# A change to a kernel

A Trainium2 kernel in Tile. Each change is traced through the code before it is run; then its result is given, and at the end why.

## The inputs

From the reference program:

~~~python
D_MODEL = 1024
BATCH = 1
SEQ = 512
DEPTH = 1
D_MIX = D_MODEL
N_MIXERS = 4
GROUP_W = D_MIX // N_MIXERS
HEAD_DIM = 64
N_HEADS_G = GROUP_W // HEAD_DIM
SSD_STATE = 128
SSD_CONV = 4
SSD_CHUNK = 128
RWKV_DECAY_LORA = 32
RWKV_A_LORA = 32
RWKV_GATE_LORA = 64
RWKV_GN_EPS = 64e-5
GLA_DK = GROUP_W // 2
GLA_HEAD_K = GLA_DK // N_HEADS_G
GLA_GATE_LORA = 16
GLA_GATE_TAU = 16.0
GLA_CHUNK = 64
MLSTM_CONV = 4
MLSTM_CHUNK = 64
N_EXPERTS = 32
TOP_K = 4
D_EXPERT = D_MODEL
SWIGLU_LIMIT = 7.0
SWIGLU_ALPHA = 1.702
EXPERT_BLOCK = 128
PLE_DIM = 256
DEEPNORM_ALPHA = (2 * DEPTH) ** 0.25
DEEPNORM_BETA = (8 * DEPTH) ** -0.25
LN_EPS = 1e-5
NORM_EPS = 1e-5
SSD_SPLITS = (GROUP_W, GROUP_W, SSD_STATE, SSD_STATE, N_HEADS_G)
RWKV_SPLITS = (GROUP_W, GROUP_W, GROUP_W, RWKV_DECAY_LORA, RWKV_A_LORA, RWKV_GATE_LORA)
GLA_SPLITS = (GLA_DK, GLA_DK, GROUP_W, GLA_GATE_LORA, GROUP_W)
MLSTM_SPLITS = (GROUP_W, GROUP_W, GROUP_W, N_HEADS_G, N_HEADS_G, GROUP_W)
~~~

The reference program's inputs, by name, type and shape:

~~~text
x: float32 [1, 512, 1024]
p: float32 [1, 1, 512, 256]
w_in: float32 [1, 1024, 3484]
w_out: float32 [1, 1024, 1024]
ln1_g: float32 [1, 1024]
ln1_b: float32 [1, 1024]
ssd_conv_w: float32 [1, 4, 512]
ssd_conv_b: float32 [1, 512]
ssd_a_log: float32 [1, 4]
ssd_dt_bias: float32 [1, 4]
ssd_d: float32 [1, 4]
ssd_norm_g: float32 [1, 256]
rwkv_mu: float32 [1, 896]
rwkv_w0: float32 [1, 256]
rwkv_w_up: float32 [1, 32, 256]
rwkv_a0: float32 [1, 256]
rwkv_a_up: float32 [1, 32, 256]
rwkv_g_up: float32 [1, 64, 256]
rwkv_k_k: float32 [1, 256]
rwkv_k_a: float32 [1, 256]
rwkv_r_k: float32 [1, 4, 64]
rwkv_ln_g: float32 [1, 256]
rwkv_ln_b: float32 [1, 256]
gla_gate_up: float32 [1, 16, 128]
gla_gate_b: float32 [1, 128]
gla_norm_g: float32 [1, 256]
mlstm_conv_w: float32 [1, 4, 512]
mlstm_conv_b: float32 [1, 512]
mlstm_i_b: float32 [1, 4]
mlstm_f_b: float32 [1, 4]
mlstm_norm_g: float32 [1, 256]
router_w: float32 [1, 1024, 32]
router_b: float32 [1, 32]
exp_w_gu: float32 [1, 32, 1024, 2048]
exp_b_gu: float32 [1, 32, 2048]
exp_w_down: float32 [1, 32, 1024, 1024]
exp_b_down: float32 [1, 32, 1024]
ple_gate_w: float32 [1, 1024, 1024]
ple_proj: float32 [1, 256, 1024]
ln2_g: float32 [1, 1024]
ln2_b: float32 [1, 1024]
~~~

## The kernel

This version passes the check below. Parts that the changes do not touch are left out, as marked.

~~~python
import math
from contextlib import ExitStack
import concourse.bass as bass
import concourse.tile as tile
from concourse import mybir
from concourse._compat import with_exitstack
F32 = mybir.dt.float32
F32R = mybir.dt.float32r
BF = mybir.dt.bfloat16
I32 = mybir.dt.int32
U32 = mybir.dt.uint32
AF = mybir.ActivationFunctionType
ALU = mybir.AluOpType
PSUM = bass.MemoryType.PSUM
DRAM = bass.MemoryType.DRAM
ALPHA = 2.0 ** 0.25
T = 512
D = 1024
E = 32
NT = 4
KT = 8
C0 = math.exp(-0.5)
SLOTS = {"rb": 14, "xh": 8, "wr": 2, "wh": 2, "wl": 2, "zb": 4, "zc": 7, "yy": 2, "rc": 4, "rd": 6, "mc": 5, "md": 4}
BANKS = {"r": 2, "o": 1, "p": 2, "m": 3}
RING2 = 8
RING3, XG, AB = 8, 2, 2
CAP = 96
NS = CAP // 32
OPT = {"conv": ("sx0",), "lnt": ("vv","va","aa","va"), "lov": ("zb",), "pl": (0,5,8,13,16,21), "pt": (), "em": 20, "wk": 6, "ml": 0, "hold": 0, "gm": (0,), "pe": 0, "order": "SABZDIgvLqmoM", "wm": (10,8,0), "bn": (), "ad": (), "rb": (2,0,3), "pf": {(0,1):15}, "ex": 4, "xq": 1, "aq": 1,  "ap": 2, "t1": (8,8), "pa": 1,  "op": ((2,1),(0,))}
EMPTY = 4096.0
BLOCKS = ["lora", "rk0", "rk1", "rr0", "rr1", "rv0", "rv1", "small", "sx0", "sx1", "sB", "sC",
          "mq0", "mq1", "mk0", "mk1", "gq", "gk"]
BI = {n: i for i, n in enumerate(BLOCKS)}
GROUPS = ["sz", "go", "mv", "gv", "mo"]
GI = {n: i for i, n in enumerate(GROUPS)}
PV = {}
def _pv(name, n):
    PV[name] = (sum(w for _, w in PV.values()), n)
# ... lines 39 to 41 left out
NPV = sum(w for _, w in PV.values())
@with_exitstack
def tile_hybrid_trunk(ctx: ExitStack, tc: tile.TileContext, A, out, dbg=None):
    nc = tc.nc
    v, s, g, pe, sy = nc.vector, nc.scalar, nc.gpsimd, nc.tensor, nc.sync
    const = ctx.enter_context(tc.tile_pool(name="const", bufs=1))
    dram = ctx.enter_context(tc.tile_pool(name="dram", bufs=1, space=DRAM))
    ident = const.tile([128, 128], F32, name="ident")
# ... lines 50 to 52 left out
    ones = const.tile([128, 128], F32, name="ones")
    v.memset(ones, 1.0)
    tri = const.tile([128, 128], F32, name="tri")
    g.affine_select(out=tri, in_=ones, compare_op=ALU.is_ge, fill=0.0, base=0,
                    pattern=[[1, 128]], channel_multiplier=-1)
    x1d = dram.tile([T, D], F32, name="x1d")
    accd = dram.tile([T, D], F32, name="accd")
    ovt = dram.tile([128, E + 2], F32, name="ovt")
    ove = dram.tile([128, 1], I32, name="ove")
    R = {
        "rankm": const.tile([128, NT, E], F32, name="rankm"),
        "aux": const.tile([128, NT, E, 5], BF, name="aux"),
        "cnt": const.tile([128, E], F32, name="cnt"),
        "biasd": dram.tile([96, 3 * D], BF, name="biasd"),
        "sel": const.tile([96, E], BF, name="sel"),
        "iota": const.tile([128, 128], BF, name="iota"), "iota3": const.tile([128, NS, 4, 32], BF, name="iota3"),
        "row": const.tile([128, 1], F32, name="row"), "auxi": const.tile([128, NT, 2], BF, name="auxi"), "mx": const.tile([128, NT, 8], F32, name="mx"), "oh": const.tile([128, NT, 4, E], BF, name="oh"),
    }
    rbp = ctx.enter_context(tc.tile_pool(name="rbp", bufs=1, side="right"))
# ... lines 72 to 76 left out
def _rsqrt(nc, pool, y, x, scale, eps, name):
    v = nc.vector
    z, a = pool.tile(y.shape, F32, name=name + "z"), pool.tile(y.shape, F32, name=name + "a")
# ... lines 80 to 95 left out
def mixers(tc, nc, A, rbp, dram, mix, ctx, ident, ones, tri, x1d, accd, R, dbg):
    v, s, g, pe, sy = nc.vector, nc.scalar, nc.gpsimd, nc.tensor, nc.sync
    mp = mix.enter_context(tc.tile_pool(name="mp", bufs=1))
    wk = mix.enter_context(tc.tile_pool(name="wk", bufs=1))
    wq = mix.enter_context(tc.tile_pool(name="wq", bufs=1))
    early = ExitStack()
    wrp = ctx.enter_context(tc.tile_pool(name="wrp", bufs=1, side="right"))
    wz = early.enter_context(tc.tile_pool(name="wz", bufs=1, side="right"))
    pg = mix.enter_context(tc.tile_pool(name="pg", bufs=1, space=PSUM))
    def tl(tag, shape, name, dtype=F32):
        return {"rb": rbp, "zb": wz, "zc": wz, "rd": wz, "wr": wrp, "yy": wq, "rc": wq, "mc": wq}.get(tag, wk).tile(shape, dtype, name=name, tag=tag, bufs=SLOTS[tag])
    def ps(tag, name):
        return pg.tile([128, 512], F32, name=name, tag=tag, bufs=BANKS[tag])
    def mm(o, l, r, start=True, stop=True, **kw):
        pe.matmul(o, l, r, start=start, stop=stop, **kw)
    def flat(t):
        return t.rearrange("p a b -> p (a b)")
    W2 = [128, 2, 512]
    def split(src, shape, name, hi="wh", lo="wl", raw="wr"):
        w = tl(raw, shape, name)
        sy.dma_start(w, src)
        wh, wl = tl(hi, shape, name + "h", F32R), tl(lo, shape, name + "l", F32R)
        s.activation(wh, w, AF.Copy)
        (v if (raw if raw == "zb" else name[:2]) in OPT["lov"] else g).tensor_sub(wl, w, wh.bitcast(F32))
        return wh, wl
    def wsplit(i):
        return split(A["wA"][i], [128, KT, 128], "w")
    def warm(n):
        p = ps("m", "warm")
        for _ in range(n):
            mm(p, wt[:, 0:128], wt)
    wt = mp.tile([128, 512], BF, name="wt")
# ... lines 128 to 132 left out
    pv = mp.tile([128, NPV], F32, name="pv")
    tv = mp.tile([128, 16], F32, name="tv")
    up = mp.tile([128, 256], F32, name="up")
    gup = mp.tile([128, 128], F32, name="gup")
    gv = mp.tile([128, 4, 256], F32, name="gv")
    for t_, n in ((pv, "pv"), (tv, "tv"), (up, "up")):
        nc.scalar.dma_start(t_, A[n])
    nc.scalar.dma_start(gup[96:112], A["gup"])
    nc.scalar.dma_start(flat(gv), A["gv"].to_broadcast([128, 1024]))
    def P(name, i=0, t=pv):
        o, n = PV[name]
        assert i < n
        return t[:, o + i:o + i + 1]
    omu = mp.tile([128, 7], F32, name="omu")
    v.tensor_scalar(omu, pv[:, 0:7], -1.0, 1.0, op0=ALU.mult, op1=ALU.add)
    pvh = mp.tile([128, NPV], F32, name="pvh")
    v.tensor_scalar(pvh, pv, 0.5, None, op0=ALU.mult)
    H = lambda name, i=0: P(name, i, pvh)
    kb = mp.tile([128, 2], F32, name="kb")
# ... lines 152 to 160 left out
    m64 = mp.tile([128, 2, 64], F32, name="m64")
    g.memset(m64, 1.0)
    for q in range(2):
        r = slice(64 * q, 64 * q + 64)
        for i in range(2):
            g.affine_select(out=m64[r, i], in_=m64[r, i], compare_op=ALU.is_ge, fill=0.0, base=-i,
                            pattern=[[1, 64]], channel_multiplier=-1)
    mbd = mp.tile([128, 128], F32, name="mbd")
    g.tensor_copy(mbd, tri)
    g.memset(mbd[0:64, 64:128], 0.0)
    def proj(name):
        i = BI[name]
        wh, wl = w0 if i == 0 else wsplit(i)
        p = ps("p", "pj")
        n = 0
        for a, b in ((wh, xh), (wl, xh), (wh, xl)):
            for k in range(KT):
                if i == 0 and n in (2, 4, 6):
                    warm(OPT["wm"][1])
                mm(p, a[:, k], b[k // 2][:, k % 2], start=(n == 0), stop=(n == 3 * KT - 1))
                n += 1
        return p
    def projt(name):
        i = GI[name]
        w = [split(A["wT"][i, h], [128, 4, 256], "w") for h in range(2)]
        for c in range(NT):
            tk = slice(128 * c, 128 * c + 128)
            p = ps("p", "pt")
            n = 0
            for a, b in ((0, xh), (1, xh), (0, xl)):
                for k in range(KT):
                    mm(p[:, 0:256], b[k // 2][:, k % 2, tk], w[k // 4][a][:, k % 4], start=(n == 0), stop=(n == 3 * KT - 1))
                    n += 1
            yield p[:, 0:256]
    Y = {}
    def finish_tm(name, k, i, y, tag, pt="m"):
        if k // 2 not in Y:
            Y[k // 2] = (tl(tag, W2, name + "h", F32R), tl(tag, W2, name + "l", F32R))
        yh, yl = Y[k // 2]
        tk = slice(128 * i, 128 * i + 128)
        p = ps(pt, "yT")
        for j in range(2):
            pe.transpose(p[:, 128 * j:128 * j + 128], y[:, 128 * j:128 * j + 128], ident)
        pp_ = p[:, 0:256].rearrange("p (j t) -> p j t", j=2)
        s.activation(yh[:, :, tk], pp_, AF.Copy)
        R["done"] = v.tensor_sub(yl[:, :, tk], pp_, yh[:, :, tk].bitcast(F32)).ins
        if dbg is not None and name in dbg:
            sy.dma_start(dbg[name][128 * i:128 * i + 128], y)
    def rsqrt(y, x, scale, eps, name):
        _rsqrt(nc, mp, y, x, scale, eps, name)
    def shift_mix(p, i, dst):
        s.activation(dst, p, AF.Copy, scale=omu[:, i:i + 1])
        v.scalar_tensor_tensor(dst[:, 1:], p[:, :511], P("mu", i), dst[:, 1:], op0=ALU.mult, op1=ALU.add)
    HP = [(j, p, slice(64 * p, 64 * p + 64)) for j in range(2) for p in range(2)]
    def rwkv():
# ... lines 216 to 221 left out
        for j in range(2):
            c = slice(128 * j, 128 * j + 128)
            p = ps("r", "zw")
            mm(p, up[0:32, c], lo[0:32])
            s.activation(sgw[:, j], p, AF.Tanh, scale=0.5, bias=H("w0", j))
            p = ps("r", "za")
            mm(p, up[32:64, c], lo[32:64])
            s.activation(aa[:, j], p, AF.Tanh, scale=0.5, bias=H("a0", j))
            p = ps("r", "zg")
            mm(p, up[64:128, c], lo[64:128])
            s.activation(gg[:, j], p, AF.Copy)
        rk_ = tl("rb", W2, "rk")
        for j in range(2):
# ... lines 235 to 239 left out
        cs = tl("zb", W2, "cs")
        v.tensor_tensor_scan(flat(cs), flat(ris), flat(sgw), 0.0, op0=ALU.mult, op1=ALU.add)
        v.tensor_sub(sgw, cs, sgw)
        ep, em, eex = tl("rb", W2, "ep"), tl("rb", W2, "em"), sgw
        s.activation(ep, cs, AF.Exp, scale=-C0 / 2)
        s.activation(em, cs, AF.Exp, scale=C0 / 2)
        s.activation(eex, sgw, AF.Exp, scale=-C0 / 2)
# ... lines 247 to 253 left out
        s.activation(rn, rn, AF.Exp, scale=-0.5, bias=kb[:, 0:1])
# ... lines 255 to 260 left out
        AR = [tl("rb", [128, 8, 2, 64], f"AR{j}") for j in range(2)]
        KB = [tl("rb", [128, 8, 2, 64], f"KB{j}") for j in range(2)]
# ... lines 263 to 267 left out
        pend = mp.tile([128, 2, 8, 1], F32, name="pend")
# ... lines 269 to 272 left out
        G = [tl("rb", [128, 2, 4, 2, 64], f"G{i}") for i in range(NT)]
        gd = dram.tile([2, NT, 2, 4, 32, 32], F32, name="gd")
# ... lines 275 to 314 left out
        td = [dram.tile([2, 2, 32, 512], F32, name=f"td{n}") for n in range(2)]
        for t_, src in zip(td, (Tx, Tn)):
            sy.dma_start(t_.rearrange("q d b n -> (q d b) n"), flat(src))
        AQ = tl("rb", [128, 32, 32], "AQ")
# ... lines 319 to 338 left out
        SS = mp.tile([128, 2, 2, 2, 64], F32, name="SS", tag="SS")
        g.memset(SS, 0.0)
        SP = mp.tile([128, 2, 64], F32, name="SP")
        def turned(c):
            tk = slice(64 * c, 64 * c + 64)
            KT_, VU = tl("rd", [128, 256], "KT"), tl("rd", [128, 4, 64], "VU")
            p_ = ps("o", "kT")
            for j in range(2):
                pe.transpose(p_[:, 128 * j:128 * j + 128], KB[j][:, c].rearrange("p a b -> p (a b)"), ident)
                pe.transpose(p_[0:64, 256 + 128 * j:384 + 128 * j], rv_[:, j, tk], ident)
            s.activation(KT_, p_[:, 0:256], AF.Copy)
            s.activation(VU[0:64].rearrange("p a b -> p (a b)"), p_[0:64, 256:512], AF.Copy)
            return KT_, VU
        ahead = turned(0)
        for c in range(8):
            i, cc = c // 2, c % 2
            S0, S1 = SS[:, c % 2], SS[:, (c + 1) % 2]
            KT_, VU = ahead
            if c < 7:
                ahead = turned(c + 1)
            W = tl("rd", [128, 4, 64], "W")
# ... lines 360 to 392 left out
            mu = mp.tile([128, 3, 4], F32, name=f"rmu{i}")
# ... lines 394 to 432 left out
    Z = {}
    q8 = lambda n: mp.tile([128, NT, 8], F32, name=n)
    q4 = lambda n: mp.tile([128, NT, 4], F32, name=n)
    def bc4(ap):
        return ap[:, None].to_broadcast([128, NT, 4])
    def group(name, fn, tag="zb"):
        t_ = Z[name] = tl(tag, [128, NT, 256], "z_" + name)
        for i, p in enumerate(projt(name)):
            if fn == "value":
                s.activation(t_[:, i], p, AF.Copy)
            else:
                s.activation(t_[:, i], p, AF.Tanh, scale=0.5)
            if fn == "silu":
                v.scalar_tensor_tensor(t_[:, i], t_[:, i], 1.0, p, op0=ALU.add, op1=ALU.mult)
    def small():
# ... lines 448 to 451 left out
        for i in range(NT):
            pe.transpose(p[:, 128 * i:128 * i + 128], sm[:, 128 * i:128 * i + 128], ident)
        v.tensor_copy(flat(smt), p)
        sx_, se, z1, z2, po = q8("spx"), q8("spe"), q8("spz"), q8("spz2"), q8("spp")
        v.tensor_tensor(sx_[:, :, 0:4], smt[:, :, 0:4], bc4(tv[:, 0:4]), op=ALU.add)
        v.scalar_tensor_tensor(sx_[:, :, 4:8], smt[:, :, 64:68], -1.0, bc4(tv[:, 8:12]), op0=ALU.mult, op1=ALU.subtract)
        ipre = q4("ipre")
        v.tensor_tensor(ipre, smt[:, :, 32:36], bc4(tv[:, 12:16]), op=ALU.add)
        v.scalar_tensor_tensor(se, sx_, -1.0, sx_, op0=ALU.mult, op1=ALU.min)
        s.activation(se, se, AF.Exp)
        v.tensor_scalar(z1, se, 2.0, None, op0=ALU.add)
        v.reciprocal(z1, z1)
# ... lines 464 to 471 left out
        Z["sp"], Z["ipre"] = sx_, ipre
        ris64 = tl("mc", [128, 512], "ris64")
        g.memset(ris64, 1.0)
        g.memset(ris64.rearrange("p (c t) -> p c t", t=64)[:, :, 0:1], 0.0)
        p = ps("m", "gz")
        mm(p, gup[96:112], sm[96:112])
        la, ge, eq = (tl("zc", [128, 512], n) for n in ("la", "ge", "eq"))
        s.activation(ge, p, AF.Abs, bias=P("ggb"))
        s.activation(ge, ge, AF.Exp, scale=-1.0)
        s.activation(ge, ge, AF.Ln, bias=kb[:, 1:2])
        v.tensor_scalar(la, p, P("ggb"), 0.0, op0=ALU.add, op1=ALU.min)
        v.tensor_sub(la, la, ge)
        v.tensor_tensor_scan(ge, ris64, la, 0.0, op0=ALU.mult, op1=ALU.add)
        s.activation(eq, ge, AF.Exp, scale=1.0 / 16)
        s.activation(ge, ge, AF.Exp, scale=-1.0 / 16)
        Z["la"], Z["ge"], Z["eq"] = la, ge, eq
    def wide(src, name, tag="mc"):
        t = tl(tag, [128, NT, 4, 32], name)
        g.memset(t, 0.0)
        v.tensor_copy(t[:, :, :, 0], src)
        return t.rearrange("p i h c -> p i (h c)")
    def rows_of(src, name, pt, tag):
        w = wide(src, name + "w", tag)
        p = ps(pt, name)
        for c in range(NT):
            pe.transpose(p[:, 128 * c:128 * c + 128], w[:, c], ident)
        return p
    def cols_of(rows, name, pt):
        p = ps(pt, name)
        for c in range(NT):
            pe.transpose(p[:, 128 * c:128 * c + 128], rows[:, 128 * c:128 * c + 128], ident)
        return p.rearrange("p (i h c) -> p i h c", i=NT, h=4)[:, :, :, 0]
    h64_ = lambda t: t.rearrange("p (h d) -> p h d", d=64)
    def ssd():
        sp = Z["sp"]
        xs, Bf, Cf = Z["xs"], Z["Bf"], Z["Cf"]
        sA, adt = mp.tile([128, 4], F32, name="sA"), q4("adt")
        s.activation(sA, tv[:, 4:8], AF.Exp)
        v.scalar_tensor_tensor(adt, sp[:, :, 0:4], -1.0, bc4(sA), op0=ALU.mult, op1=ALU.mult)
        p = ps("m", "acum")
        mm(p[:, 0:16], tri, flat(adt))
        mm(p[:, 16:32], ones, flat(adt))
        ac = mp.tile([128, 2, NT, 4], F32, name="ac")
        v.tensor_copy(ac.rearrange("p i a b -> p (i a b)"), p[:, 0:32])
        nac, dst_, etot, eac = q4("nac"), q4("dst"), q4("etot"), q4("eac")
        v.tensor_scalar(nac, ac[:, 0], -1.0, None, op0=ALU.mult)
        v.tensor_sub(dst_, ac[:, 1], ac[:, 0])
        s.activation(dst_, dst_, AF.Exp)
        s.activation(etot, ac[:, 1], AF.Exp)
        s.activation(eac, ac[:, 0], AF.Exp)
        aw = wide(adt, "adtw")
        p = ps("m", "acr")
        for c in range(NT):
            mm(p[:, 128 * c:128 * c + 128], aw[:, c], tri)
        acr = tl("mc", [128, 512], "acr")
        v.tensor_copy(acr, p)
        prev = mp.tile([128, 2, 4, 64], F32, name="prev")
        for c in range(NT):
            tk = slice(128 * c, 128 * c + 128)
            Lm = tl("mc", [128, 4, 128], "Lm")
            for h in range(4):
                g.partition_broadcast(Lm[:, h], acr[32 * h:32 * h + 1, tk])
                v.tensor_scalar(Lm[:, h], Lm[:, h], nac[:, c, h:h + 1], 0.0, op0=ALU.add, op1=ALU.min)
            s.activation(Lm, Lm, AF.Exp)
            p = ps("m", "G")
            mm(p[:, 0:128], Bf[:, tk], Cf[:, tk])
            pe.transpose(p[:, 128:256], Bf[:, tk], ident)
            for j in range(2):
                pe.transpose(p[:, 256 + 128 * j:384 + 128 * j], xs[j][:, tk], ident)
            Gm = tl("md", [128, 2, 128], "Gm")
            v.tensor_mul(Gm[:, 0], p[:, 0:128], tri)
            s.activation(Gm[:, 1], p[:, 128:256], AF.Copy)
            v.tensor_tensor(Lm, Lm, Gm[:, 0:1].to_broadcast([128, 4, 128]), op=ALU.mult)
            xc, xd = tl("md", [128, 4, 64], "xc"), tl("mc", [128, 2, 256], "xd")
            v.tensor_tensor(xc, h64_(p[:, 256:512]), sp[:, c, 0:4, None].to_broadcast([128, 4, 64]), op=ALU.mult)
            v.tensor_mul(xd[:, 0], p[:, 256:512], gv[:, 0])
            py = ps("m", "y")
            for h in range(4):
                mm(py[:, 64 * h:64 * h + 64], Lm[:, h], xc[:, h])
            if c:
                mm(py[:, 256:512], Cf[:, tk], flat(prev[:, c % 2]))
            if c < NT - 1:
                g.tensor_tensor(h64_(xd[:, 1]), xc, dst_[:, c, :, None].to_broadcast([128, 4, 64]), op=ALU.mult)
                p = ps("m", "st")
                mm(p[:, 0:256], Gm[:, 1], xd[:, 1])
                nx = prev[:, (c + 1) % 2]
                if c:
                    v.tensor_tensor(nx, prev[:, c % 2], etot[:, c, :, None].to_broadcast([128, 4, 64]), op=ALU.mult)
                    v.tensor_tensor(nx, nx, h64_(p[:, 0:256]), op=ALU.add)
                else:
                    v.tensor_copy(nx, h64_(p[:, 0:256]))
            if c:
                finish_tm("y_ssd", 0, c - 1, y, "yy")
            y = tl("md", [128, 256], "ys")
            v.tensor_tensor(y, xd[:, 0], py[:, 0:256], op=ALU.add)
            if c:
                yo = tl("md", [128, 256], "yo")
                v.tensor_tensor(h64_(yo), h64_(py[:, 256:512]), eac[:, c, :, None].to_broadcast([128, 4, 64]), op=ALU.mult)
                g.tensor_add(y, y, yo)
            v.tensor_mul(y, y, Z["sz"][:, c])
            sq, sr = tl("md", [128, 256], "sq"), mp.tile([128, 2], F32, name=f"srs{c}")
# ... lines 573 to 576 left out
    def mlstm():
        mq, mk, vm = Z["mq"], Z["mk"], Z["mv"]
        csp, Gr, one, nm = (tl("rc", [128, 512], n) for n in ("csp", "Gr", "one", "nm"))
        g.memset(one, 1.0)
        v.tensor_tensor_scan(csp, one, rows_of(Z["sp"][:, :, 4:8], "spf", "m", "mc"), 0.0, op0=ALU.mult, op1=ALU.add)
        v.tensor_tensor(Gr, csp, rows_of(Z["ipre"], "ipr", "m", "mc"), op=ALU.add)
        v.tensor_tensor_scan(nm, one, Gr, 0.0, op0=ALU.mult, op1=ALU.max)
        v.tensor_sub(csp, csp, nm)
        v.tensor_scalar(nm, nm, -1.0, None, op0=ALU.mult)
        gtm, emr = q4("gtm"), q4("emr")
        v.tensor_copy(gtm, cols_of(Gr, "gtm", "m"))
        s.activation(emr, cols_of(csp, "emr", "m"), AF.Exp)
        for i in reversed(range(NT)):
            ti = slice(128 * i, 128 * i + 128)
            nb = tl("mc", [128, 4, 128], "nb")
            pn = ps("m", "num")
            for h in range(4):
                j, hs = h // 2, slice(64 * (h % 2), 64 * (h % 2) + 64)
                g.partition_broadcast(nb[:, h], nm[32 * h:32 * h + 1, ti])
                Wm = tl("mc", [128, NT, 128], "Wm")
                for c in range(i):
                    s.activation(Wm[:, c], nb[:, h], AF.Exp, bias=gtm[:, c, h:h + 1])
                v.tensor_scalar(Wm[:, i], nb[:, h], gtm[:, i, h:h + 1], 0.0, op0=ALU.add, op1=ALU.min)
                s.activation(Wm[:, i], Wm[:, i], AF.Exp)
                Wv = flat(Wm[:, 0:i + 1])
                g.tensor_mul(Wm[:, i], Wm[:, i], tri)
                p = ps("m", "sc")
                for c in range(i + 1):
                    mm(p[:, 128 * c:128 * c + 128], mk[hs, j, 128 * c:128 * c + 128], mq[hs, j, ti])
                v.scalar_tensor_tensor(Wv, p[:, 0:128 * i + 128], 0.125, Wv, op0=ALU.mult, op1=ALU.mult)
                for c in range(i + 1):
                    mm(pn[:, 65 * h:65 * h + 65], Wm[:, c], vm[:, c, h], start=(h == 0 and c == 0),
                       stop=(h == 3 and c == i), skip_group_check=True)
            nd = pn[:, 0:260].rearrange("p (h d) -> p h d", d=65)
            rd = mp.tile([128, 5, 4], F32, name=f"rd{i}")
            v.tensor_copy(rd[:, 0], nd[:, :, 64])
            v.scalar_tensor_tensor(rd[:, 1], rd[:, 0], -1.0, rd[:, 0], op0=ALU.mult, op1=ALU.max)
            v.tensor_max(rd[:, 1], rd[:, 1], emr[:, i])
            v.reciprocal(rd[:, 1], rd[:, 1])
            y, sq = tl("md", [128, 256], "ym"), tl("md", [128, 256], "sqm")
            b64 = lambda t: t[:, :, None].to_broadcast([128, 4, 64])
            v.tensor_tensor(h64_(y), nd[:, :, 0:64], b64(rd[:, 1]), op=ALU.mult)
            v.scalar_tensor_tensor(y, Z["mo"][:, i], 1.0, y, op0=ALU.add, op1=ALU.mult)
# ... lines 620 to 625 left out
            v.tensor_tensor(h64_(y), h64_(y), b64(rd[:, 4]), op=ALU.mult)
            (v if i in OPT["gm"] else g).tensor_mul(y, y, gv[:, 3])
            finish_tm("y_mlstm", 6, i, y, "rb", "o")
    def gla():
# ... lines 630 to 635 left out
        for h in range(4):
            r = slice(32 * h, 32 * h + 32)
            v.scalar_tensor_tensor(qb[h // 2][r, h % 2], pq[r], 32 ** -0.5, eq[r], op0=ALU.mult, op1=ALU.mult)
        ki, kd = la, ge
        v.tensor_mul(ki, proj("gk"), ge)
        c64 = lambda t: t.rearrange("p (c t) -> p c t", t=64)
        elast = c64(eq)[:, :, 63:64]
        g.tensor_tensor(c64(kd), c64(ki), elast.to_broadcast([128, 8, 64]), op=ALU.mult)
        p = ps("m", "kdt")
        for c in range(NT):
            pe.transpose(p[:, 128 * c:128 * c + 128], kd[:, 128 * c:128 * c + 128], ident)
        kdt = tl("mc", [128, NT, 128], "kdt")
        s.activation(flat(kdt), p, AF.Copy)
        gs = tl("mc", [128, 8, 64], "gs")
        g.memset(gs[:, 0], 0.0)
        pc = [ps("m", "ct0"), ps("m", "ct1")]
        for c in range(7):
            i, cp = c // 2, c % 2
            r = slice(64 * cp, 64 * cp + 64)
            for h in range(4):
                mm(pc[cp][32 * h:32 * h + 32, 64 * i:64 * i + 64], kdt[r, i, 32 * h:32 * h + 32],
# ... lines 657 to 661 left out
        for c in range(NT):
            tk = slice(128 * c, 128 * c + 128)
            p = ps("m", "ga")
            for i in range(2):
                mm(p[:, 256 * i:256 * i + 256], ki[:, tk], qb[i][:, :, tk])
            at = tl("mc", [128, 4, 128], "at")
            v.tensor_tensor(at, p.rearrange("p (h t) -> p h t", h=4), mbd[:, None].to_broadcast([128, 4, 128]),
                            op=ALU.mult)
            po = ps("m", "go")
            for h in range(4):
                mm(po[:, 64 * h:64 * h + 64], at[:, h], vg[:, c, 64 * h:64 * h + 64], start=(h == 0), stop=(h == 3),
                   skip_group_check=True)
            for cp in range(2):
                if c == 0 and cp == 0:
                    continue
                t64 = slice(128 * c + 64 * cp, 128 * c + 64 * cp + 64)
                for h in range(4):
                    mm(po[64 * cp:64 * cp + 64, 64 * h:64 * h + 64], qb[h // 2][:, h % 2, t64], gs[:, 2 * c + cp],
                       start=False, skip_group_check=True)
            if c:
                finish_tm("y_gla", 4, c - 1, y, "xh")
            sq, y = tl("md", [128, 256], "sqg"), tl("md", [128, 256], "yg")
            gr = mp.tile([128, 2, 4], F32, name=f"grs{c}")
# ... lines 685 to 698 left out
        v.tensor_copy(R["row"], it[:, 0:1])
# ... lines 700 to 718 left out
    def residual():
# ... lines 720 to 725 left out
        L["rb"] = mp.tile([128, E], F32, name="rb")
        sy.dma_start(L["rb"], A["rb"].to_broadcast([128, E]))
        lnT = mp.tile([128, 2, KT], F32, name="lnT")
# ... lines 729 to 736 left out
        L["rs"] = mp.tile([128, E], F32, name="rsum")
# ... lines 738 to 743 left out
    def mixed(p, i, kq, w, first, last):
        tk = slice(128 * i, 128 * i + 128)
        for kk in range(2):
            for y, u in ((0, 0), (1, 0), (0, 1)):
                mm(p, Y[kq][y][:, kk, tk], w[u][:, kk], start=(first and kk + y + u == 0), stop=(last and kk + u == 2))
    def added(p, i, h, total=None):
        hs = slice(512 * h, 512 * h + 512)
        if total is None:
            v.tensor_add(xt[i][:, hs], xt[i][:, hs], p)
        else:
            v.scalar_tensor_tensor(xt[i][:, hs], p, 1.0, xt[i][:, hs], op0=ALU.mult, op1=ALU.add, accum_out=total)
    def wout(h, kq, *tags):
        return split(A["wO"][h, kq], [128, 2, 512], "wo", *tags)
    seq = ["rb"] * 7 + ["r2"] * RING2 + ["rb"] * (SLOTS["rb"] - 9) + ["wr"] * 2 + ["r3"] * RING3 + ["rb"] * 2
    room = {**SLOTS, "r2": RING2, "r3": RING3, "pp": NT}
    def raw(look=False):
        n = R["n"]
        if n < len(seq) + OPT["ex"]:
            tag = (seq[:-2] + ["pp"] * OPT["ex"] + seq[-2:])[n]
        else:
            tag = seq[(n - OPT["ex"]) % len(seq)]
        if look:
            return tag, R["at"].get(tag, 0) % room[tag]
        R["n"] += 1
        R["at"][tag] = R["at"].get(tag, 0) + 1
        return R["pools"][tag].tile([128, D], F32, name="w", tag=tag, bufs=room[tag])
    def ahead(n):
        for _ in range(n):
            R["taken"].append(raw(look=True))
            w = raw()
            sy.dma_start(w, A["we"][0, len(R["pre"])])
            R["pre"].append(w)
# ... lines 776 to 792 left out
    mi = mp.tile([128, NT, 8], U32, name="mi")
    st = mp.tile([128, NT, 2], F32, name="st")
    ag = mp.tile([128, NT, 2], F32, name="ag")
    rs = mp.tile([128, NT, 2], F32, name="rs")
    mskb = mp.tile([128, NT, E], BF, name="mskb")
    i32f = mp.tile([128, E], F32, name="i32f")
    trib, onb = mp.tile([128, 128], BF, name="trib"), mp.tile([128, 128], BF, name="onb")
    def norm1(i):
        for h in range(2):
            if h == 1 and OPT["hold"]:
                p = banks[i]
                mixed(p, i, 3, w3[h], False, True)
            else:
                p = ps("m" if OPT["hold"] else "pr"[(i + h) % 2], "mix")
                mixed(p, i, 3, w3[h], True, True)
            added(p, i, h, st[:, i, h:h + 1])
        v.tensor_scalar(ag[:, i, 0:1], st[:, i, 0:1], st[:, i, 1:2], -1.0 / D, op0=ALU.add, op1=ALU.mult)
        s.activation(mp.tile([128, D], BF, name="dev", tag="SS"), xt[i], AF.Square, bias=ag[:, i, 0:1], accum_out=ag[:, i, 1:2])
        rsqrt(rs[:, i, 0:1], ag[:, i, 1:2], 1.0 / D, 1e-5, f"ln{i}")
# ... lines 812 to 852 left out
    def xs():
        Z["xs"] = [conv(f"sx{j}", "scw", "scb", j) for j in range(2)]
    def bc():
        Z["Bf"] = conv("sB", "scw", "scb", 2)
        Z["Cf"] = conv("sC", "scw", "scb", 3)
    def go():
        group("go", "silu")
        for i in range(NT):
            g.tensor_mul(Z["go"][:, i], Z["go"][:, i], gv[:, 2])
    def qk():
        for nm, i in (("mq", 0), ("mk", 2)):
            Z[nm] = tl("rb", W2, nm)
            for j in range(2):
                conv(f"{nm}{j}", "mcw", "mcb", i + j, Z[nm][:, j])
    def mvs():
        Z["mv"] = mp.tile([128, NT, 4, 65], F32, name="mv")
        g.memset(Z["mv"][:, :, :, 64:65], 1.0)
        for i, p in enumerate(projt("mv")):
            s.activation(Z["mv"][:, i, :, 0:64], h64_(p), AF.Copy)
# ... lines 872 to 877 left out
    R["bp"] = ctx.enter_context(tc.tile_pool(name="bp", bufs=1, side="right"))
    R["bias"] = R["bp"].tile([96, 3 * D], BF, name="bias")
    R["ring2"] = ctx.enter_context(tc.tile_pool(name="ring2", bufs=RING2, side="right"))
# ... lines 881 to 911 left out
def moe(ctx, tc, nc, A, ident, rbp, R, x1d, accd, ovt, ove, out, dbg):
    v, s, g, pe, sy = nc.vector, nc.scalar, nc.gpsimd, nc.tensor, nc.sync
    ring2, bias = R["ring2"], R["bias"]
    xp = ctx.enter_context(tc.tile_pool(name="xp", bufs=1))
    xg = [xp.tile([128, NS, 256], F32, name=f"xg{i}", tag=f"xg{i}") for i in range(XG)]
    g.memset(xg[0], 0.0)
    ep = ctx.enter_context(tc.tile_pool(name="ep", bufs=1))
    hp = ctx.enter_context(tc.tile_pool(name="hp", bufs=1))
    dp = ctx.enter_context(tc.tile_pool(name="dp", bufs=2))
    R["pools"]["r3"] = ctx.enter_context(tc.tile_pool(name="ring3", bufs=RING3))
    tp = ctx.enter_context(tc.tile_pool(name="tp", bufs=1))
    R["pools"]["pp"] = tp
    ppt = []
    pp = ctx.enter_context(tc.tile_pool(name="pp", bufs=1, space=PSUM))
    def bank(tag, name):
        return pp.tile([128, 512], F32, name=name, tag=tag, bufs={"tr": 2, "gu": 3, "dn": 3}[tag])
    x1q, accq = (t.rearrange("t (c n) -> (t c) n", c=4) for t in (x1d, accd))
    ixs = ep.tile([128, E, NS], I32, name="ixs")
    gate = ep.tile([128, E, NS], F32, name="gate")
    off = ep.tile([128, 1], F32, name="off")
    for c in range(4):
        g.memset(off[32 * c:32 * c + 32], 4 * EMPTY + c)
    def onehots(e, pool):
        pt = pool.tile([128, NT, NS, 128], BF, name="pt")
        for i in range(NT):
            v.tensor_scalar(pt[:, i].rearrange("p s c -> p (s c)"), R["iota3"].rearrange("p s c t -> p (s c t)"),
                            R["rankm"][:, i, e:e + 1], None, op0=ALU.is_equal)
        return pt
    def place(e, src):
        t = dp.tile([128, NS], F32, name="tok")
        v.tensor_add(t, src[:, :, 0], src[:, :, 1])
        return v.tensor_scalar(ixs[:, e], t, 4.0, off, op0=ALU.mult, op1=ALU.add)
    def picked(pt, rhs, n):
        p = bank("tr", "tr")
        m = None
        for s_ in range(NS):
            for i in range(NT):
                m = ordered(pe.matmul(p[:, 8 * s_:8 * s_ + n], pt[:, i, s_], rhs(i), start=(s_ == 0 and i == 0),
                                      stop=(s_ == NS - 1 and i == NT - 1), skip_group_check=True))
        d = dp.tile([128, NS, 5], F32, name="d")
        v.tensor_copy(d[:, :, 0:n], p[:, 0:8 * NS].rearrange("p (a b) -> p a b", b=8)[:, :, 0:n])
        return m, d
    state = {"pin": False}
    def ordered(m):
        if state["pin"]:
            tc.keep_in_program_order(m)
        return m
    def first():
        m, d = picked(onehots(0, ep), lambda i: R["auxi"][:, i], 2)
        x = place(0, d)
        return m.ins, x.ins, load(0)
    def gates():
        mx, oh = R["mx"], R["oh"]
        gt, gs = ep.tile([128, NT, 4], F32, name="gt"), ep.tile([128, NT], F32, name="gs")
# ... lines 966 to 970 left out
        og = dp.tile([128, NT, 4, E], F32, name="og", bufs=1)
        v.tensor_tensor(og, oh, gt[:, :, :, None].to_broadcast([128, NT, 4, E]), op=ALU.mult)
        gw = ep.tile([128, NT, E], F32, name="gw")
# ... lines 974 to 980 left out
    def dispatch(e):
        _, d = picked(onehots(e, dp), lambda i: R["aux"][:, i, e], 5)
        if e:
            place(e, d)
        t = dp.tile([128, NS], F32, name="gsum")
        v.tensor_add(t, d[:, :, 2], d[:, :, 3])
        v.tensor_add(gate[:, e], t, d[:, :, 4])
    def load(e):
        for s_ in range(NS):
            last = g.indirect_dma_start(out=xg[e % XG][:, s_], out_offset=None, in_=x1q,
                                        in_offset=bass.IndirectOffsetOnAxis(ap=ixs[:, e, s_:s_ + 1], axis=0),
                                        bounds_check=4 * T - 1, oob_is_err=False).ins
        return last
# ... lines 994 to 1016 left out
    def pump():
        while len(ring) < len(srcs) and unit(None, srcs[len(ring)]):
            pass
    for i in range(len(srcs)):
        kept[i] = False
    def used(i):
        kept[i] = True
        pump()
    def turned(sources, name):
        p = bank("tr", "tr")
        out = []
        for n, src in enumerate(sources):
            for j in range(2):
                ordered(pe.transpose(p[:, 256 * n + 128 * j:256 * n + 128 * j + 128], src[:, 128 * j:128 * j + 128], ident))
        for n, nm in enumerate(name):
            t = hp.tile([128, 2, 128], F32, name=nm, tag=nm[0], bufs=2 * NS)
            s.activation(t.rearrange("p a b -> p (a b)"), p[:, 256 * n:256 * n + 256], AF.Copy)
            out.append(t)
        return out
    def xq(e, s_):
        return xg[e % XG][:, s_]
    def opened(e, tag, o, w):
        p = bank(tag, tag)
        sel = R["sel"][:, e:e + 1].to_broadcast([96, 32])
        for c in range(4):
            with tc.issue_after(mm0) if e == 0 else ExitStack():
                ordered(pe.matmul(p[32 * c:32 * c + 32, 0:w], sel, bias[:, o + w * c:o + w * c + w], start=True, stop=False,
                                  tile_position=(0, 32 * c)))
        return p
    def up(p, e, xT, ks, last):
        for k in ks:
            for c in range(4):
                w = ring[base(e) + 2 * k + c // 2][:, 512 * (c % 2):512 * (c % 2) + 512]
                ordered(pe.matmul(p[32 * c:32 * c + 32], xT[:, k % 2, 32 * (k // 2):32 * (k // 2) + 32], w,
                                  start=False, stop=(k == KT - 1), tile_position=(0, 32 * c)))
            if last:
                used(base(e) + 2 * k)
                used(base(e) + 2 * k + 1)
    def down(p, e, hT, ks, last):
        m = None
        for k in ks:
            for c in range(4):
                w = ring[base(e) + 16 + k][:, 256 * c:256 * c + 256]
                m = ordered(pe.matmul(p[32 * c:32 * c + 32, 0:256], hT[:, k % 2, 32 * (k // 2):32 * (k // 2) + 32], w,
                                      start=False, stop=(k == KT - 1), tile_position=(0, 32 * c)))
            if last:
                used(base(e) + 16 + k)
        return m
    def swiglu(p):
        a, b, c = (dp.tile([128, 256], F32, name=n, tag=n, bufs=AB) for n in "abc")
        v.tensor_scalar(a, p[:, 0:256], 7.0, None, op0=ALU.min)
        s.activation(c, a, AF.Sigmoid, scale=1.702)
        v.tensor_scalar(b, p[:, 256:512], 7.0, -7.0, op0=ALU.min, op1=ALU.max)
        v.scalar_tensor_tensor(b, b, 1.0, a, op0=ALU.add, op1=ALU.mult)
        v.tensor_mul(b, b, c)
        return b
    def put(e, s_, p):
        y = dp.tile([128, 256], F32, name="y", bufs=4)
        last = s.activation(y, p[:, 0:256], AF.Copy, scale=gate[:, e, s_:s_ + 1]).ins
        return last, g.indirect_dma_start(out=accq, out_offset=bass.IndirectOffsetOnAxis(ap=ixs[:, e, s_:s_ + 1], axis=0),
                                          in_=y, in_offset=None, compute_op=ALU.add, bounds_check=4 * T - 1,
                                          oob_is_err=False).ins
    def embed():
        at = base(OPT["em"]) - 3
        pT, *pw = ring[at:at + 3]
        for i in range(NT):
            ppt.append(tp.tile([128, D], F32, name=f"pp{i}", tag="pp", bufs=NT))
# ... lines 1084 to 1092 left out
    def blocks():
        fl, pos, M = (ep.tile([128, 4, E], F32, name=n) for n in ("ofl", "opos", "oM"))
# ... lines 1095 to 1097 left out
        on = ep.tile([128, 4 * E], F32, name="oon")
        v.memset(on, 1.0)
        v.tensor_tensor_scan(f2(pos), on, f2(fl), 0.0, op0=ALU.mult, op1=ALU.add)
        tot = ep.tile([128, 1], I32, name="otot")
        v.tensor_copy(tot, pos[:, 3, E - 1:E])
        v.tensor_scalar(pos, pos, R["row"], -1.0, op0=ALU.subtract, op1=ALU.add)
        v.scalar_tensor_tensor(M, pos, 0.0, fl, op0=ALU.is_equal, op1=ALU.mult)
        tab = ep.tile([128, E + 2], F32, name="otab")
# ... lines 1106 to 1111 left out
        idx = ep.tile([128, E], F32, name="oidx")
        v.scalar_tensor_tensor(idx, R["iota"][:, 0:E], -1.0, tab[:, 0:E], op0=ALU.add, op1=ALU.mult)
        v.tensor_reduce(tab[:, E + 1:E + 2], idx, axis=mybir.AxisListType.X, op=ALU.add)
        ei = ep.tile([128, 1], I32, name="oei")
# ... lines 1116 to 1118 left out
        row = ep.tile([1, 128], I32, name="orow")
        sy.dma_start(row, ove.rearrange("p o -> o p"))
        return tot, row
    def overflow(then):
        with tc.tile_pool(name="ov", bufs=1) as ov:
            n = nc.values_load(tot[0:1, 0:1], min_val=0, max_val=24)
            with tc.For_i(0, n, 1) as j:
                e = nc.values_load(row[0:1, bass.ds(j, 1)], engines=[mybir.EngineType.SP], min_val=0, max_val=E - 1)
                tab = ov.tile([128, E + 2], F32, name="tab")
                sy.dma_start(tab, ovt[bass.ds(j, 1)].to_broadcast([128, E + 2]))
                w32 = ov.tile([128, NT, E], F32, name="w32")
                rk = ov.tile([128, NT, 4], F32, name="rk")
# ... lines 1131 to 1137 left out
                ax = ov.tile([128, NT, 5], BF, name="ax")
                v.tensor_copy(ax[:, :, 0:2], R["auxi"])
                v.tensor_copy(ax[:, :, 2:5], rk[:, :, 1:4])
                pt = ov.tile([128, NT, 128], BF, name="pt")
# ... lines 1142 to 1145 left out
                d = ov.tile([128, 8], F32, name="d")
                gi_ = ov.tile([128, 1], I32, name="gi")
# ... lines 1148 to 1151 left out
                def big(name):
                    return ring2.tile([128, D], F32, name=name, tag="r2", bufs=RING2)
# ... lines 1154 to 1158 left out
                def turn_(src, n, name):
                    t = big(name).rearrange("p (k t) -> p k t", t=128)
                    for h in range(n // 4):
                        p = bank("tr", "tr")
                        for k in range(4):
                            pe.transpose(p[:, 128 * k:128 * k + 128], src[:, 512 * h + 128 * k:512 * h + 128 * k + 128],
                                         ident)
                        v.tensor_copy(t[:, 4 * h:4 * h + 4].rearrange("p a b -> p (a b)"), p)
                    return t
                def product(ps, xT, units, view, o):
                    for k in range(KT):
                        wt = big("wt")
                        sy.dma_start(wt[:, None], A["we"][bass.ds(e, 1), units[k]].rearrange("o p n -> p o n"))
                        for i in range(2):
                            pe.matmul(ps[i], xT[:, k], view(wt, i), start=(k == 0), stop=(k == KT - 1))
                    bb = big("bb")
                    sy.dma_start(bb, A["bias"][bass.ds(e, 1), o:o + D].to_broadcast([128, D]))
                    for i in range(2):
                        t = view(bb, i)
                        v.tensor_add(t, t, ps[i].rearrange("p (c n) -> p c n", n=256))
                    return bb
# ... lines 1180 to 1212 left out
        more = e + 1 < E
# ... lines 1214 to 1250 left out
    def weights(src, pools, q=sy):
        turn[0] += 1
        w = ring2.tile([128, D], F32, name="w", tag="r2", bufs=RING2)
        q.dma_start(w, src)
        hi, lo = (pools[i][0].tile([128, D], F32R, name=x, tag=pools[i][1], bufs=pools[i][2]) for i, x in enumerate(("wh", "wl")))
        s.activation(hi, w, AF.Copy)
        (g if turn[0] % 8 in OPT['pt'] else v).tensor_sub(lo, w, hi.bitcast(F32))
        return hi, lo
    r3 = R["pools"]["r3"]
    def transposed(src):
        hi, lo = (r3.tile([128, KT, 128], F32R, name="h" + x, tag="r3", bufs=RING3) for x in "hl")
        for h in range(2):
            p = bank("tr", "tr")
            for k in range(4):
                pe.transpose(p[:, 128 * k:128 * k + 128], src[:, 512 * h + 128 * k:512 * h + 128 * k + 128], ident)
            p = p.rearrange("p (k t) -> p k t", t=128)
            s.activation(hi[:, 4 * h:4 * h + 4], p, AF.Copy, scale=ALPHA)
            v.scalar_tensor_tensor(lo[:, 4 * h:4 * h + 4], p, ALPHA, hi[:, 4 * h:4 * h + 4].bitcast(F32), op0=ALU.mult,
                                   op1=ALU.subtract)
        return hi, lo
# ... lines 1271 to 1273 left out
    tl = ctx.enter_context(tc.tile_pool(name="tl", bufs=1))
    l2 = []
    def finish():
        hs = []
        for i in range(NT):
            hs.append(ring2.tile([128, D], F32, name=f"h{i}", tag="r2", bufs=RING2))
# ... lines 1280 to 1283 left out
        if not l2:
            l2.extend(xp.tile([128, D], F32, name=n, tag=f"xg{i}") for i, n in enumerate(("l2g", "l2b")))
# ... lines 1286 to 1288 left out
        for i in range(NT):
            hT = transposed(hs[i])
            cuts = [slice(0, 512), slice(512, D)] if i < NT - 1 else [slice(0, 512), slice(512, 768), slice(768, D)]
            st = tl.tile([128, 3, 6], F32, name="st", bufs=2)
            q = None
            for h, n in enumerate(cuts):
# ... lines 1295 to 1302 left out
                a = dp.tile([128, 512], F32, name="sg", tag="gs"[h % 2] + "t", bufs=1)[:, :w]
# ... lines 1304 to 1307 left out
            ag = tl.tile([128, 4], F32, name="ag", bufs=2)
# ... lines 1309 to 1317 left out
_INS = ['x', 'p', 'w_in', 'w_out', 'ln1_g', 'ln1_b', 'ssd_conv_w', 'ssd_conv_b', 'ssd_a_log', 'ssd_dt_bias', 'ssd_d',
# ... lines 1319 to 1322 left out
_OUTS = [((1, 512, 1024), 'float32')]
def _lay_out(inp, experts=True):
    import numpy as np
    a = {k: np.asarray(v) for k, v in inp.items()}
# ... lines 1327 to 1376 left out
def kernel(**inputs):
# ... lines 1378 to 1384 left out
    for name, a in _lay_out({n: inputs[n] for n in _INS}).items():
        arrays[f"in_{name}_dram"] = a
        A[name] = nc.dram_tensor(f"in_{name}_dram", a.shape, _mybir.dt.from_np(a.dtype), kind="ExternalInput").ap()
    outs = []
    for i, (shape, dtype) in enumerate(_OUTS):
        dt = _mybir.dt.from_np(_np.dtype(dtype))
        outs.append(nc.dram_tensor(f"out_{i}_dram", shape, dt, kind="ExternalOutput").ap())
# ... lines 1392 to 1396 left out
~~~

## The check

Each version is built for the chip and then run in the instruction-level simulator with its race detector on. The run must end, and the outputs must be finite and agree with the reference within bounds. A version can fail by a data race, a semaphore race, a deadlock, NaN or inf, wrong values, a read of memory that it has not written, or a refusal by the build. The simulator fills memory that was never written with NaN and refuses most reads of bytes that still belong to an earlier tile. Tile gives a tile its slot at its first write; tiles of one tag take their slots in the order in which the code first writes them, while other ready work may be reordered; a deadlock over slots is found when the kernel is built.

## Change 1, to the kernel above

~~~diff
--- before.py
+++ after.py
@@ -168,6 +168,11 @@
     mbd = mp.tile([128, 128], F32, name="mbd")
     g.tensor_copy(mbd, tri)
     g.memset(mbd[0:64, 64:128], 0.0)
+    idb, neg = mp.tile([128, 128], BF, name="idb"), mp.tile([128, 128], BF, name="neg")
+    v.tensor_copy(idb, ident)
+    v.tensor_scalar(neg, tri, -1.0, 1e9, op0=ALU.add, op1=ALU.mult)
+    def masked4(p):
+        mm(p, idb, neg[:, None].to_broadcast([128, 4, 128]), start=False, stop=True, skip_group_check=True)
     def proj(name):
         i = BI[name]
         wh, wl = w0 if i == 0 else wsplit(i)
@@ -519,29 +524,25 @@
         s.activation(dst_, dst_, AF.Exp)
         s.activation(etot, ac[:, 1], AF.Exp)
         s.activation(eac, ac[:, 0], AF.Exp)
-        aw = wide(adt, "adtw")
-        p = ps("m", "acr")
-        for c in range(NT):
-            mm(p[:, 128 * c:128 * c + 128], aw[:, c], tri)
-        acr = tl("mc", [128, 512], "acr")
-        v.tensor_copy(acr, p)
         prev = mp.tile([128, 2, 4, 64], F32, name="prev")
         for c in range(NT):
             tk = slice(128 * c, 128 * c + 128)
             Lm = tl("mc", [128, 4, 128], "Lm")
+            p = ps("m", "acr")
             for h in range(4):
-                g.partition_broadcast(Lm[:, h], acr[32 * h:32 * h + 1, tk])
-                v.tensor_scalar(Lm[:, h], Lm[:, h], nac[:, c, h:h + 1], 0.0, op0=ALU.add, op1=ALU.min)
-            s.activation(Lm, Lm, AF.Exp)
+                mm(p[:, 128 * h:128 * h + 128], adt[:, c, h:h + 1].to_broadcast([128, 128]), tri, start=(h == 0), stop=False,
+                   skip_group_check=True)
+            masked4(p)
+            for h in range(4):
+                s.activation(Lm[:, h], p[:, 128 * h:128 * h + 128], AF.Exp, bias=nac[:, c, h:h + 1])
             p = ps("m", "G")
             mm(p[:, 0:128], Bf[:, tk], Cf[:, tk])
             pe.transpose(p[:, 128:256], Bf[:, tk], ident)
             for j in range(2):
                 pe.transpose(p[:, 256 + 128 * j:384 + 128 * j], xs[j][:, tk], ident)
-            Gm = tl("md", [128, 2, 128], "Gm")
-            v.tensor_mul(Gm[:, 0], p[:, 0:128], tri)
-            s.activation(Gm[:, 1], p[:, 128:256], AF.Copy)
-            v.tensor_tensor(Lm, Lm, Gm[:, 0:1].to_broadcast([128, 4, 128]), op=ALU.mult)
+            Gm = tl("md", [128, 128], "Gm")
+            v.tensor_tensor(Lm, Lm, p[:, None, 0:128].to_broadcast([128, 4, 128]), op=ALU.mult)
+            s.activation(Gm, p[:, 128:256], AF.Copy)
             xc, xd = tl("md", [128, 4, 64], "xc"), tl("mc", [128, 2, 256], "xd")
             v.tensor_tensor(xc, h64_(p[:, 256:512]), sp[:, c, 0:4, None].to_broadcast([128, 4, 64]), op=ALU.mult)
             v.tensor_mul(xd[:, 0], p[:, 256:512], gv[:, 0])
@@ -553,7 +554,7 @@
             if c < NT - 1:
                 g.tensor_tensor(h64_(xd[:, 1]), xc, dst_[:, c, :, None].to_broadcast([128, 4, 64]), op=ALU.mult)
                 p = ps("m", "st")
-                mm(p[:, 0:256], Gm[:, 1], xd[:, 1])
+                mm(p[:, 0:256], Gm, xd[:, 1])
                 nx = prev[:, (c + 1) % 2]
                 if c:
                     v.tensor_tensor(nx, prev[:, c % 2], etot[:, c, :, None].to_broadcast([128, 4, 64]), op=ALU.mult)
@@ -588,25 +589,34 @@
         s.activation(emr, cols_of(csp, "emr", "m"), AF.Exp)
         for i in reversed(range(NT)):
             ti = slice(128 * i, 128 * i + 128)
-            nb = tl("mc", [128, 4, 128], "nb")
-            pn = ps("m", "num")
+            nb, wd = tl("mc", [128, 4, 128], "nb"), tl("mc", [128, 4, 128], "wd")
+            pn, p = ps("m", "num"), ps("m", "nb")
             for h in range(4):
-                j, hs = h // 2, slice(64 * (h % 2), 64 * (h % 2) + 64)
-                g.partition_broadcast(nb[:, h], nm[32 * h:32 * h + 1, ti])
+                mm(p[:, 128 * h:128 * h + 128], ident[:, 32 * h:32 * h + 1].to_broadcast([128, 128]), nm[:, ti], start=(h == 0), stop=False,
+                   skip_group_check=True)
+            if i:
+                s.activation(flat(nb), p, AF.Copy)
+            masked4(p)
+            for h in range(4):
+                s.activation(wd[:, h], p[:, 128 * h:128 * h + 128], AF.Exp, bias=gtm[:, i, h:h + 1])
+            hs = lambda h: (slice(64 * (h % 2), 64 * (h % 2) + 64), h // 2)
+            p = ps("m", "sc")
+            for h in range(4):
+                mm(p[:, 128 * h:128 * h + 128], mk[*hs(h), ti], mq[*hs(h), ti])
+            v.scalar_tensor_tensor(flat(wd), p, 0.125, flat(wd), op0=ALU.mult, op1=ALU.mult)
+            for h in range(4):
+                mm(pn[:, 65 * h:65 * h + 65], wd[:, h], vm[:, i, h], start=(h == 0), stop=(i == 0 and h == 3), skip_group_check=True)
+            for h in range(4) if i else ():
                 Wm = tl("mc", [128, NT, 128], "Wm")
                 for c in range(i):
                     s.activation(Wm[:, c], nb[:, h], AF.Exp, bias=gtm[:, c, h:h + 1])
-                v.tensor_scalar(Wm[:, i], nb[:, h], gtm[:, i, h:h + 1], 0.0, op0=ALU.add, op1=ALU.min)
-                s.activation(Wm[:, i], Wm[:, i], AF.Exp)
-                Wv = flat(Wm[:, 0:i + 1])
-                g.tensor_mul(Wm[:, i], Wm[:, i], tri)
+                Wv = flat(Wm[:, 0:i])
                 p = ps("m", "sc")
-                for c in range(i + 1):
-                    mm(p[:, 128 * c:128 * c + 128], mk[hs, j, 128 * c:128 * c + 128], mq[hs, j, ti])
-                v.scalar_tensor_tensor(Wv, p[:, 0:128 * i + 128], 0.125, Wv, op0=ALU.mult, op1=ALU.mult)
-                for c in range(i + 1):
-                    mm(pn[:, 65 * h:65 * h + 65], Wm[:, c], vm[:, c, h], start=(h == 0 and c == 0),
-                       stop=(h == 3 and c == i), skip_group_check=True)
+                for c in range(i):
+                    mm(p[:, 128 * c:128 * c + 128], mk[*hs(h), 128 * c:128 * c + 128], mq[*hs(h), ti])
+                v.scalar_tensor_tensor(Wv, p[:, 0:128 * i], 0.125, Wv, op0=ALU.mult, op1=ALU.mult)
+                for c in range(i):
+                    mm(pn[:, 65 * h:65 * h + 65], Wm[:, c], vm[:, c, h], start=False, stop=(h == 3 and c == i - 1), skip_group_check=True)
             nd = pn[:, 0:260].rearrange("p (h d) -> p h d", d=65)
             rd = mp.tile([128, 5, 4], F32, name=f"rd{i}")
             v.tensor_copy(rd[:, 0], nd[:, :, 64])
~~~

### Trace

1. The diff, hunk by hunk.
 - Setup: two BF tiles `idb` and `neg` [128,128] in `mp` (256 bytes each), and `masked4(p)`, one matmul over a whole 512-column bank.
 - ssd head: `aw`, the `acr` bank and the `acr` mc tile go; an `acr` bank of tag `m` per trip takes four matmuls plus the mask; four Exp reads follow.
 - ssd middle: `Gm` becomes [128,128] in `md`; `Lm` is multiplied directly from the `G` bank.
 - ssd state: the left operand becomes `Gm`.
 - mlstm: `nb` and a new `wd` in `mc`, banks `num`, `nb`, `sc` of tag `m`; the diagonal block of all four heads goes through one `sc` bank; off-diagonal blocks keep one `sc` bank per head.

2. Constants. `v.tensor_scalar(neg, tri, -1.0, 1e9, ...)` gives 0 where tri is 1 (column t >= row s) and -1e9 elsewhere. `tri` and `ident` are set before mixers reads them. With `idb` stationary, row s of the product is `neg[s, t]`, repeated four times over 512 columns. The 3-D moving operand against a 2-D output has the form of `mm(p[:, 256 * i:256 * i + 256], ki[:, tk], qb[i][:, :, tk])`. Both operands are BF and the output is 512 fp32, one bank. Growth is 512 bytes per partition; the pool total cannot be formed, since tiles of mixers and `xt` are in left-out lines.

3. ssd, the `acr` bank. Does accumulation work with start only at h=0? At h=0 the start clears the written bits of the bank and writes columns 0:128. At h=1..3, columns 128:512 have clear bits, so they overwrite. `masked4` then adds everywhere. The Trainium skill states that first-flag rule per bank. Every left operand, `adt[:, c, h:h+1].to_broadcast([128, 128])`, spans 128 partitions, as do `tri` and `idb`, so a single row tile writes the bank. A zero-step stationary operand already exists in `opened`.

4. ssd values. The product is sum over k<=t of adt[k], equal in every row; Exp adds `nac[:, c, h:h+1]`, which is minus the cumulative sum at row s. For t >= s this is the old exponent up to rounding; for t < s the exponent is near -1e9 and Exp gives 0. The dropped `tri` multiply on G is therefore covered by zeros in `Lm`, G being finite. `Lm` times `p[:, None, 0:128]` takes one PSUM input and one SBUF input on VectorE, which is permitted.

5. ssd slots. Trip c=0: `acr`, `G` and `y` take the three `m` banks; `st` needs `acr` back, whose last readers are four Exps that wait on nothing later. Trip 1: `acr` needs `G`, freed after `Lm`, `Gm`, `xc`, `xd` are formed; `G` needs `y`, freed by `v.tensor_tensor(y, xd[:, 0], py...)`. At c=3 there is no `st`; the order is the same. The mc tag loses `adtw` and `acr`, so pressure falls. `Gm` is written by ScalarE before the `st` matmul reads it. No cycle appears in the printed lines.

6. mlstm, the `nb` bank, i=3. `ident[:, 32 * h:32 * h + 1]` broadcast selects row 32h of `nm`. Could other rows hold NaN? `wide` memsets to 0 before filling column 0 of each 32, so the other transposed rows are zeros and the scans, add and negate keep them finite. The four products fill the bank; `s.activation(flat(nb), p, AF.Copy)` reads the unmasked partial sum, then `masked4` adds. The later write to read bytes is a dependency the framework tracks between ScalarE and TensorE, and the Trainium skill says a synchronised read of a partial sum is allowed. `wd` reads after the mask. All operands here use 128 rows.

7. mlstm, the diagonal `sc` bank. The new lines are `p = ps("m", "sc")` and `mm(p[:, 128 * h:128 * h + 128], mk[*hs(h), ti], mq[*hs(h), ti])`, with `hs(h)` giving rows `slice(64 * (h % 2), 64 * (h % 2) + 64)`. By hand:
 - h=0: rows 0:64, j=0, columns 0:128.
 - h=1: rows 64:128, j=0, columns 128:256.
 - h=2: rows 0:64, j=1, columns 256:384.
 - h=3: rows 64:128, j=1, columns 384:512.
 All four write partitions 0:128 of the same 2 KiB bank. Contraction rows 0:64 and 64:128 are two row tiles of the array, since the row position follows the operand's start partition. Is anything between h=0 and h=1 a wait? The loop holds only matmuls on one engine; no read of `p` lies between them. Disjoint columns do not help, because the conflict is per bank and quadrant.

8. Does TensorE's program order close it? The Trainium skill says that different row tiles may not access one PSUM bank at once and that software must keep them apart; it measured a collision error for two such writes at 4 or more fp32 columns, and here there are 128. Tiles in different row groups start about 4 ns apart and run concurrently, so in-order completion does not keep their writes apart. The framework gives two TensorE instructions queue order only, and that is enough except across row tiles.

9. Comparison with the removed lines. Formerly `p = ps("m", "sc")` stood inside `for h`, with one `hs` per bank: at i=3, four matmuls of the same rows per bank, then a new bank for the next head. The removed structure thus gave each row tile its own bank. The printed gla code keeps the same separation: `pc = [ps("m", "ct0"), ps("m", "ct1")]` indexed by `cp`, which also picks rows 64*cp. The remaining `for c in range(i)` loop keeps one row tile per bank. The new diagonal loop alone breaks this, in every trip i=3, 2, 1, 0.

10. Rest of mlstm. `pn` gets start at h=0 only; heads 1..3 overwrite onto cleared bits, and c<i blocks add. At i=0 the group ends at h=3 and `nb` is never written or read. At i=3, mc holds `nb`, `wd` and up to three `Wm`; the fourth waits for the first `Wm`, whose matmuls need nothing later. Banks: `pn`, `nb`, `sc`; the next `sc` waits for `nb`, read out by the Exps. No deadlock follows. The tail of mlstm is partly left out and not judged.

11. Weighing. Arithmetic, masks, written bits and slots hold in the printed lines. The unresolved item is 512 bytes of space. The fault that follows from the code is step 7: adjacent matmuls from row tiles 0 and 64 into one `sc` bank with no wait, present in every trip. The forecast is a reported PSUM bank conflict, first met in mlstm at i=3 between h=0 and h=1.

Verdict before the run: it fails with a data race (chance of passing: 10 in 100).

### Result

The version failed with a data race.

~~~text
PsumBankConflict: PSUM bank conflict (core 0): PE WRITE(sc_2892) and the earlier PE WRITE(sc_2892) both use PSUM bank 0, partitions 0-31, and nothing orders them: the earlier instruction is PE instruction #1471 and engine PE is only synchronized with PE instructions through #1453. PSUM collision: two Tensor Engine matmuls from different row tiles (stationary operands at SBUF partitions 0 and 64, tiling mode 64x128) write the same PSUM bank quadrant (partitions 0-127 and 0-127) without ordering. The PE array runs different row tiles of one tiling mode concurrently; on trn2 this is NRT error 1004 (PSUM_COLLISION) at 4 or more fp32 columns per matmul and silently wrong sums at 1-2 columns.
Prior Instruction I-2893 :  PE Matmult out=[dt.float32@sc_2892_set:[[512, 128], [1, 128]]] in=[dt.float32@mq_2449_set+384:[[1024, 64], [1, 128]], dt.float32@mk_2526_set+384:[[1024, 64], [1, 128]]] start_tensor_calc=True stop_tensor_calc=True tile_size=(64, 128) tile_position=(0, 0) 
Current Instruction I-2894 :  PE Matmult out=[dt.float32@sc_2892_set+128:[[512, 128], [1, 128]]] in=[dt.float32@mq_2449_set+65920:[[1024, 64], [1, 128]], dt.float32@mk_2526_set+65920:[[1024, 64], [1, 128]]] start_tensor_calc=True stop_tensor_calc=True tile_size=(64, 128) tile_position=(64, 0) 
~~~

## Trying a fix

Step 7 found this fault: I-2893 is head 0 (SBUF partition 0, `tile_position=(0, 0)`) and I-2894 head 1 (partition 64), both writing `sc_2892` in bank 0, with their inputs at 384 = columns of `i=3`. The repair is to give each row tile its own bank.

~~~diff
--- before.py
+++ after.py
@@ -601,8 +601,10 @@
                 s.activation(wd[:, h], p[:, 128 * h:128 * h + 128], AF.Exp, bias=gtm[:, i, h:h + 1])
             hs = lambda h: (slice(64 * (h % 2), 64 * (h % 2) + 64), h // 2)
-            p = ps("m", "sc")
-            for h in range(4):
-                mm(p[:, 128 * h:128 * h + 128], mk[*hs(h), ti], mq[*hs(h), ti])
-            v.scalar_tensor_tensor(flat(wd), p, 0.125, flat(wd), op0=ALU.mult, op1=ALU.mult)
+            for q in range(2):
+                p = ps("m", "sc")
+                for j in range(2):
+                    mm(p[:, 128 * j:128 * j + 128], mk[*hs(2 * j + q), ti], mq[*hs(2 * j + q), ti])
+                wq_ = wd.rearrange("p (j q) t -> p j q t", q=2)[:, :, q]
+                v.scalar_tensor_tensor(wq_, p[:, 0:256].rearrange("p (j t) -> p j t", j=2), 0.125, wq_, op0=ALU.mult, op1=ALU.mult)
             for h in range(4):
                 mm(pn[:, 65 * h:65 * h + 65], wd[:, h], vm[:, i, h], start=(h == 0), stop=(i == 0 and h == 3), skip_group_check=True)
~~~

Heads 0 and 2 now share one bank and heads 1 and 3 another, so no bank holds two row tiles. In first-write order the `m` banks are `nb`, `sc`, `sc`, `num`; `num` waits only for the readers of `nb`, so three slots suffice. No tile space is added. A remaining risk is the strided view of `wd`. Chance of passing: 77 in 100.

The patched version passed the check.

The pass confirms the split by row tile, the strided view of `wd` and the build's space and slots; nothing was run on a chip. The patch cures the fault: the matmuls of heads 0 and 1 write different banks, with no wait added between them. It gives up the change's single `sc` bank and single multiply for all four heads, using two of each. The `nb` tile left unwritten at `i=0` did no harm.

## Why change 1 failed

Different row tiles may not write one PSUM bank at the same time, even at disjoint columns, and queue order on TensorE does not keep them apart; the rule is in the Trainium skill's PSUM page. Before the change, `p = ps("m", "sc")` stood inside `for h`, so each head, and with it each row tile, had its own bank. On a chip, the skill measured error 1004 for such writes at 4 or more fp32 columns, and each matmul here writes 128.

The trace in hindsight. The forecast was right, and by the real cause: steps 7, 8 and 11 decided it, and the result confirms the first meeting at i=3. Two slot details are off without changing the outcome. Step 5 leaves out the `m` bank that `finish_tm` takes for `yT` in trips 1 to 3. In step 10 the fourth `Wm` need not wait for the first, since `wd` is last read by the diagonal matmuls, which come before the first `Wm`. Among the claims that rest on unseen lines are the space total in step 2 and the tail of mlstm in step 10; the patched version keeps both and passes, which settles both doubts. That slots do not deadlock is also borne out for the failing version, since it reached the simulator. The trace named no second fault, and the patched run showed none.

To carry over. When per-head matmuls are regrouped so that several heads share one PSUM bank, list the start partition of each stationary operand: heads at partitions 0 and 64 are different row tiles and, in one tiling mode and writing the same bank quadrant, need separate banks or a wait or an explicit drain between them, even at disjoint columns.
